# A change to a kernel

A Trainium2 kernel in raw Bass. Each change is traced through the code before it is run; then its result is given, and at the end why.

## The inputs

From the reference program:

~~~python
D_MODEL = 1024
BATCH = 1
SEQ = 512
DEPTH = 2
D_FF = 2816
EPS = 1e-6
FOURIER_GROUPS = 8
FOURIER_GROUP_DIM = 128
FOURIER_WIDTH = FOURIER_GROUPS * FOURIER_GROUP_DIM
DIL_PAIRS = ((128, 1), (512, 4), (2048, 16))
DIL_HEADS_PER_GROUP = 2
DIL_HEAD_DIM = 64
DIL_HEADS = DIL_HEADS_PER_GROUP * len(DIL_PAIRS)
DIL_WIDTH = DIL_HEADS * DIL_HEAD_DIM
DIL_OUT_WIDTH = DIL_HEADS_PER_GROUP * DIL_HEAD_DIM
DIFF_HEADS = 4
DIFF_HEAD_DIM = 64
DIFF_QK_WIDTH = DIFF_HEADS * 2 * DIFF_HEAD_DIM
DIFF_V_DIM = 2 * DIFF_HEAD_DIM
DIFF_V_WIDTH = DIFF_HEADS * DIFF_V_DIM
SUBLN_EPS = 1e-5
Q_BLOCK = 128
IN_WIDTH = FOURIER_WIDTH + 3 * DIL_WIDTH + 2 * DIFF_QK_WIDTH + DIFF_V_WIDTH
N_BRANCHES = 3
NUM_BUCKETS = 32
MAX_DISTANCE = 1024
N_BIAS_HEADS = DIL_HEADS + DIFF_HEADS
NEG_INF = -1e30
DEPTH_2 = 1
MEM_LEN = 256
ATTN_HEADS = 8
ATTN_KV_HEADS = 2
ATTN_HEAD_DIM = 64
ATTN_GROUP = ATTN_HEADS // ATTN_KV_HEADS
WINDOW = 128
ATTN_BLOCK = 128
ROPE_THETA = 10000.0
DN_HEADS = 4
def setup_inputs(seed=0):
    out = dict(first_inputs(seed))
    for name, value in second_inputs(seed + 1).items():
        if name != "x":
            out[name + "_2"] = value
    return out
def setup_inputs(seed=0):
    import zlib
    import numpy as np
    out = dict(_drawn_inputs(seed))
    spreads = {}
    factors = {'b_gate': 7.071,
     'g_dn_out_2': 4.432,
     'attn_sink_2': 8.0,
     'g_mix_post_2': 3.453,
     'g_cross_pre_2': 4.494,
     'g_mem_2': 2.917,
     'g_cross_post_2': 13.168,
     'g_ffn_pre_2': 11.047,
     'g_ffn_post_2': 22.847}
    for name, (base, spread) in spreads.items():
        noise = np.random.default_rng([zlib.crc32(name.encode()), seed]).standard_normal(out[name].shape)
        drawn = base * np.exp(spread * noise) if base else spread * noise
        out[name] = __import__('jax').numpy.asarray(drawn.astype(out[name].dtype))
    for name, factor in factors.items():
        out[name] = (out[name] * factor).astype(out[name].dtype)
    return out
~~~

## The kernel

This version passes the check below. Parts that the changes do not touch are left out, as marked.

~~~python
from contextlib import ExitStack, contextmanager
import numpy as np
import concourse.bass as bass
from concourse import mybir
F32 = mybir.dt.float32
F32R = mybir.dt.float32r
I32 = mybir.dt.int32
ALU = mybir.AluOpType
ACT = mybir.ActivationFunctionType
AX = mybir.AxisListType
ds = bass.ds
P = 128
S = 512
D = 1024
KT = D // P
# ... lines 16 to 19 left out
LAST_JOBS = 492
# ... lines 21 to 25 left out
class Count:
# ... lines 27 to 31 left out
    def now(self, key):
        value = self.n.get(key, self.first.get(key, 0))
        for reg, per in self.loops:
            if per.get(key, 0):
                value = reg * per[key] + value
        return value
    def up(self, key, by=1):
        self.n[key] = self.n.get(key, self.first.get(key, 0)) + by
        return by
    def next(self, key, by=1):
        self.up(key, by)
        return self.now(key)
    def take(self, key):
        value = self.now(key)
        self.up(key)
        return value
    @contextmanager
    def loop(self, eng, n, per):
        start = dict(self.n)
        if self.loops and self.carrier:
            eng.sem_inc(self.carrier, 1)
        with eng.Fori(0, n) as i:
            self.loops.append((i, per))
            yield i
            self.loops.pop()
        got = {k: v - start.get(k, self.first.get(k, 0)) for k, v in self.n.items()}
        got = {k: v for k, v in got.items() if v}
        assert got == {k: v for k, v in per.items() if v}, ("a loop's counts are", got, per)
        for k, v in got.items():
            self.n[k] += (n - 1) * v
LAYER_COLS = {"g_mix": 0, "g_ffn2": 8, "g_next": 16, "b_gate": 24, "subln": 48, "neg_lam": 49, "one_less": 50, "lam_init": 51, "g_square": 52}
LC = 60
TAIL = {n: 2 * LC + 8 * i for i, n in enumerate(
# ... lines 65 to 125 left out
    for kind, (at, size) in VEC.items():
# ... lines 127 to 131 left out
    for at, size in VEC.values():
# ... lines 133 to 167 left out
def build(nc, jobs, x_in, small_in, mem_in, pos_in, rel_in, lam_in, dft_in, hot_in, eye_in,
          window_in, chunk_in, swap_in, rows8_in, out):
    NJ = jobs.shape[0]
    with ExitStack() as ctx:
        def sb(name, shape, dt=F32):
            return ctx.enter_context(nc.sbuf_tensor(name, shape, dt))
        def sem(name):
            return ctx.enter_context(nc.semaphore(name))
        raw = sb("raw", [P, 2, KT * P])
        w_hi = sb("w_hi", [P, 2, KT * P], F32R)
        w_lo = sb("w_lo", [P, 2, KT * P], F32R)
        x = sb("x", [P, KT, S])
        u_hi = sb("u_hi", [P, KT, S], F32R)
        u_lo = sb("u_lo", [P, KT, S], F32R)
        m_hi = sb("m_hi", [P, KT, S], F32R)
        m_lo = sb("m_lo", [P, KT, S], F32R)
        T = sb("T", [P, 8, S])
        gr, sg, ur, hf, xsq, acc, std = (T[:, i] for i in range(7))
        rs = sb("rs", [P, S])
        ones = sb("ones", [P, P])
        pt = sb("pt", [P, 30, S])
# ... lines 189 to 198 left out
        eps = sb("eps", [P, 3])
        ex = sb("ex", [P, 7, S])
        banks = ctx.enter_context(nc.psum_tensor("ps", [P, 8, S], F32))
        ps = [banks[:, i] for i in range(8)]
        x_in_part = [sem(f"x_in_part{i}") for i in range(4)]
        raw_full = [[sem(f"raw_full{i}_half{half}") for half in range(2)] for i in range(2)]
        hi_done = [sem(f"hi_done{i}") for i in range(2)]
        job_half = [sem(f"job_half{i}") for i in range(2)]
        lo_done = [sem(f"lo_done{i}") for i in range(2)]
        job_done = [sem(f"job_done{i}") for i in range(2)]
        evac = [sem(f"evac{i}") for i in range(2)]
        names = """loaded setup_in mixer_in tile_squared par_ready vec_ready vec_stored tab_full silu_done h_done
            m_hi_done m_ready square_done acc_step u_hi_done u_ready stat_done std_done dve_step act_step
            out_done z_full z_act folded middle_full middle_copied pq_full q_copied y_done vt_full vt_done
            sc_full sc_free max_done exp_done prob_done tr_full tr_copied pv_full pv_copied ut_full
            ut_copied rows_full rows_copied mixw_exp mixw_done shares_stored shares_in oT_done total_done
            x_done tab2_in rope_full rope_done conv_done conv_silu rows_step gain_squared angles_ready
# ... lines 216 to 222 stand in the diff
         sc_full, sc_free, max_done, exp_done, prob_done, tr_full, tr_copied, pv_full, pv_copied, ut_full, ut_copied,
         rows_full, rows_copied, mixw_exp, mixw_done, shares_stored, shares_in, oT_done, total_done, x_done, tab2_in,
         rope_full, rope_done, conv_done, conv_silu, rows_step, gain_squared, angles_ready, tables_ready, tab3_in,
# ... lines 226 to 232 stand in the diff
        (rows_in, cross_full, chunk_terms, decay_done, next_ready, level_full, turn_copied, level_done, gates_done,
         values_ready, keys_ready, weights_ready, query_out, chunk_full, y_copied, outputs_done, state_done, rest_done) = [[sem(f"{n}{d}") for d in range(2)] for n in lane_names.split()]
        FIRST = {k + str(i): 1 for k in ("job", "slot", "half", "evac") for i in range(2)}
# ... lines 236 to 238 left out
        JOB = {f"{k}{s}": 1 for k in ("job", "evac") for s in range(2)}
        PJOB = {**JOB, "lo0": 2, "lo1": 2}
        AJOB = {**JOB, "raw0": 16, "raw1": 16, "slot0": 1, "slot1": 1, "half0": 1, "half1": 1}
        flat = pt[:, :, :].rearrange("p a n -> p (a n)")
        ident = eye[:, 0:P]
# ... lines 244 to 246 left out
        MIX_PART = 14
# ... lines 248 to 268 left out
        def tokens(r, row):
# ... lines 270 to 274 left out
        AQ, AK, AV, DQ, DK, DV, AB, DG, AO = 0, 4, 5, 6, 10, 14, 18, 19, 24
# ... lines 276 to 281 left out
        ktok = tabt[:, 0:4]
        chunk = tabt[:, 4:7].rearrange("p a n -> p (a n)")[:, 0:16 * P - 14 * 64]
        rows8 = pt[0:8, 28:30].rearrange("p a n -> p (a n)")
# ... lines 285 to 290 stand in the diff
        negative_g = stats[:, 160:192].rearrange("p (c r) -> p c r", c=4)
        key_gate = stats[:, 192:224].rearrange("p (c r) -> p c r", c=4)
        strip = stats[:, 256:268]
# ... lines 294 to 296 left out
        LANE = [[T[:, i] for i in range(7)], [pt[:, i] for i in range(6)] + [pt[:, 23]]]
# ... lines 298 to 310 left out
            return strip[:, 3 - h:11 - h]
        mem_squares = rs[:, :]
        beta_rows = T[0:8, 7]
# ... lines 314 to 320 stand in the diff
            i, j = f // 2, (f % 2) * 2 + t
            return pt[:, 24 + i, j * P:j * P + P]
        def value_bank(t, half):
# ... lines 324 to 330 left out
        CORNERS = (slice(0, 64), slice(64, 128))
# ... lines 332 to 365 left out
        FILL_BANK = (3, 6, 7, 3, 2, 3, 6, 7, 2, 3, 6, 7, 2, 3, 2, 6)
# ... lines 367 to 373 left out
        def _(sp):
# ... lines 375 to 377 left out
            def refill(i):
                for s in range(2):
                    for half in range(2):
                        w = half_of(half)
                        sp.wait_ge(lo_done[s], i * 2 + (half + 1))
                        sp.dma_start(raw[:, s, w], jobs[ds(i * 2 + s, 1), :, w].rearrange("o p n -> p (o n)")).then_inc(raw_full[s][half], 16)
            refill(0)
            refill(1)
            sp.wait_ge(vec_copied, 2)
            sp.dma_start(vec_dram, vec_sb).then_inc(vec_stored, 16)
            with sp.Fori(2, LANE_JOBS // 2) as i:
                refill(i)
            for d in range(2):
                sp.wait_ge(weights_ready[d], 4)
            with sp.Fori(LANE_JOBS // 2, NJ // 2) as i:
                refill(i)
            if NJ % 2:
                for half in range(2):
# ... lines 396 to 410 stand in the diff
                w = half_of(half)
                pool.tensor_tensor(w_lo[:, s, w], raw[:, s, w], w_hi[:, s, w].bitcast(F32), ALU.subtract).then_inc(lo_done[s], 1)
            for s in range(2):
                pool.sem_inc(lo_done[s], 2)
            def jobs_low(first, end):
                with pool.Fori(first, end) as i:
                    for s in range(2):
                        for half in range(2):
                            pool.wait_ge(hi_done[s], i * 2 + (half + 1))
                            low(s, half)
            def gates(d, s):
                g_row, ends = four(g_of[d]), decay_ends[d][s % 3]
                last = P - 1 if d == 0 else 0
# ... lines 424 to 490 left out
            for k in range(KT):
                if 1 <= k < 3:
                    pool.wait_ge(hi_done[0], CROSS_JOBS + k)
                    low(0, k - 1)
                pool.wait_ge(term_done, k + 1)
                pool.tensor_tensor(x[:, k], x[:, k], pt[:, k], ALU.add).then_inc(x_done, 1)
            for half in range(2):
                pool.wait_ge(hi_done[1], CROSS_JOBS + half + 1)
                low(1, half)
            jobs_low(CROSS_JOBS // 2 + 1, LAST_JOBS // 2)
# ... lines 501 to 516 stand in the diff
            for s in range(2):
                pe.sem_inc(job_done[s], 1)
                pe.sem_inc(job_half[s], 1)
            def job(s, hi, lo, ks=range(KT), ready=None, n=S, stat=False):
                pe.wait_ge(evac[s], c.take(f"evac{s}"))
                product(s, s, hi, lo, ks, ready, n, stat).then_inc(job_done[s], c.up(f"job{s}"))
                if stat is True:
                    statistic(n)
            def product(s, bank, hi, lo, ks, ready=None, n=S, stat=False):
                for k in ks:
                    if k in (0, KT // 2):
                        pe.wait_ge(lo_done[s], c.next(f"lo{s}"))
                    if ready:
                        pe.wait_ge(ready[0], ready[1] + (k + 1))
# ... lines 531 to 533 left out
                    last = pe.matmul(ps[bank][:, 0:n], w_hi[:, s, w], lo[:, k, 0:n], start=False, stop=k == ks[-1])
                    if k in (KT // 2 - 1, 0) and (k > 0 or KT // 2 - 1 not in ks) and k != ks[-1]:
                        last.then_inc(job_half[s], 1)
                    if stat == "tiles":
                        pe.wait_ge(tile_squared, c.next("tile_squared"))
# ... lines 539 to 542 left out
            def half_job(s, half, hi, lo, ready):
# ... lines 544 to 546 left out
                for k in range(half * KT // 2, (half + 1) * KT // 2):
# ... lines 548 to 552 left out
                    last = pe.matmul(ps[s][:, :], w_hi[:, s, w], lo[:, k], start=False, stop=k == KT - 1)
# ... lines 554 to 557 left out
            def part_of_job(s, hi, lo, ks, ready=None, n=KT):
                if 0 in ks:
                    pe.wait_ge(evac[s], c.take(f"evac{s}"))
                for k in ks:
                    if k in (0, KT // 2):
                        pe.wait_ge(lo_done[s], c.next(f"lo{s}"))
                    if ready:
                        pe.wait_ge(ready[0], ready[1] + (k + 1))
                    w = slice(k * P, k * P + P)
                    pe.matmul(ps[s][:, :], w_hi[:, s, w], hi[:, k], start=k == 0, stop=False)
                    pe.matmul(ps[s][:, :], w_lo[:, s, w], hi[:, k], start=False, stop=False)
                    last = pe.matmul(ps[s][:, :], w_hi[:, s, w], lo[:, k], start=False, stop=k == n - 1)
                    if k == KT // 2 - 1:
                        last.then_inc(job_half[s], 1)
                    if k == n - 1:
                        last.then_inc(job_done[s], c.up(f"job{s}"))
            def first_pair(hi, lo, n, ready):
                part_of_job(0, hi, lo, range(n - 1), ready, n)
# ... lines 576 to 581 stand in the diff
            def statistic_columns():
                pe.wait_ge(acc_step, c.next("acc", 8))
                for r in range(4):
                    mm = pe.matmul(ps[7][:, r:r + 1], acc[:, r * P:r * P + P], ones[:, 0:1], start=True, stop=True)
                mm.then_inc(stat_done, c.up("stat"))
            def rows_of_columns():
                for r in range(4):
# ... lines 589 to 608 stand in the diff
                    pe.wait_ge(z_act, c.take("z_act") - 1)
                    for part in range(4):
                        mm = pe.matmul(ps[2 + g % 2][:, part * P:part * P + P], pt[:, g, part * P:part * P + P],
                                       dft_c if part < 2 else dft_s, start=True, stop=True)
                    mm.then_inc(z_full, c.up("z_full"))
                def dilated_row(i):
                    if i >= 2:
                        pe.wait_ge(rows_copied, c.take("rows_copied"))
                    else:
                        c.up("rows_copied")
                    for r in range(4):
                        mm = pe.transpose(ps[6 if i == 1 else 7][0:2, r * P:r * P + P], (nmax if i < 3 else total)[:, i % 3, r], ident)
# ... lines 621 to 763 left out
            def mixers():
                ready = (u_ready, c.now("u"))
# ... lines 766 to 778 left out
                with c.loop(pe, 4, PJOB):
                    for s in range(2):
                        pe.wait_ge(evac[s], c.take(f"evac{s}"))
                        ready = (m_ready, c.now("m")) if s == 0 else None
# ... lines 783 to 793 left out
            def second():
                ready = (u_ready, c.now("u"))
# ... lines 796 to 828 left out
                with c.loop(pe, 2, PJOB):
                    job(0, m_hi, m_lo)
                    job(1, m_hi, m_lo)
                value_job(4)
                statistic_columns()
                value_job(5)
                rows_of_columns()
                value_job(6)
                value_job(7)
                m0 = c.now("m")
                c.up("m", 8)
# ... lines 840 to 861 stand in the diff
                    mm = pe.transpose(ps[6][:, r * P:r * P + P], pt[:, AV, r * P:r * P + P], ident)
                mm.then_inc(vt_full, c.up("vt_full"))
                part_of_job(0, u_hi, u_lo, range(4))
# ... lines 865 to 867 left out
                def scores(u):
                    j, r = divmod(u, 4)
                    pe.wait_ge(sc_free, c.take("sc_free"))
                    lo, hi = max(r - 1, 0) * P, min(r + 2, 4) * P
# ... lines 872 to 906 left out
            def key_products(i, other, ch):
                cs, bank = slice(ch * P, ch * P + P), four(ps[FILL_BANK[i]][:, :])
# ... lines 909 to 915 left out
            def delta_net():
# ... lines 917 to 937 left out
                for d in range(2):
                    cs = tokens_of(d, 0)
# ... lines 940 to 1124 left out
            def update(d, s, m):
# ... lines 1126 to 1128 left out
                if m < 6:
                    for t in range(2):
                        for p in range(2):
                            for b in range(2):
                                rows, at = CORNERS[p], (2 * b + t) * 64
# ... lines 1134 to 1209 left out
        def _(act):
# ... lines 1211 to 1215 left out
            def split(s, half):
                if half == 0:
                    act.wait_ge(raw_full[s][0], c.next(f"raw{s}", 16))
                    act.wait_ge(job_half[s], c.take(f"half{s}"))
                else:
                    act.wait_ge(raw_full[s][1], c.now(f"raw{s}"))
                    act.wait_ge(job_done[s], c.take(f"slot{s}"))
                act.activation(w_hi[:, s, half_of(half)], raw[:, s, half_of(half)], ACT.Copy).then_inc(hi_done[s], 1)
            def pump(s):
                split(s, 0)
                split(s, 1)
# ... lines 1227 to 1231 left out
                act.activation(xsq[:, 0:n], tile(x, k, n), ACT.Square, scale=weight).then_inc(square_done, c.up("square"))
                act.activation(tile(u_hi, k, n), tile(x, k, n), ACT.Copy, scale=gain).then_inc(u_hi_done, c.up("u_hi"))
# ... lines 1234 to 1236 left out
            def deviation_columns():
                act.wait_ge(stat_done, c.next("stat"))
                act.activation(std_columns, ps[7][:, 0:4], ACT.Sqrt, bias=eps[:, 0:1], scale=1.0 / D).then_inc(std_done, c.up("std"))
# ... lines 1240 to 1245 left out
                act.activation(tile(m_hi, k), hf if src is None else src, ACT.Copy).then_inc(m_hi_done, c.up("m_hi"))
# ... lines 1247 to 1253 left out
            def ffn(before, finish, pumped=False):
                for part, n in enumerate(FF_PARTS):
                    if part or not pumped:
                        pump(1)
                    if part == 0:
                        before()
                        deviation()
                    pump(0)
                    gate(gr, sg, 0, ACT.Silu)
                    with c.loop(act, n - 1, {**AJOB, "silu": 1, "h": 1, "m_hi": 1}) as i:
                        pump(1)
                        upper(i)
                        skip(1)
                        pump(0)
                        gate(gr, sg, 0, ACT.Silu)
                    c.up("m", n)
                    pump(1)
                    upper(n - 1)
                    skip(1)
                    pump(0)
                    if part < 2:
                        skip(0)
                        skip(1)
                        with c.loop(act, 3, AJOB):
                            pump(1)
                            pump(0)
                            skip(0)
                            skip(1)
                    else:
                        finish()
# ... lines 1284 to 1317 left out
                act.activation(tile(m_hi, g), T[:, 7 if g % 2 == 0 else 3], ACT.Copy).then_inc(m_hi_done, c.up("m_hi"))
# ... lines 1319 to 1394 left out
                    act.activation(tile(m_hi, 1 + h), ps[7 - h % 2][:, :], ACT.Copy, scale=subln).then_inc(m_hi_done, c.up("m_hi"))
# ... lines 1396 to 1448 left out
            def step(ins):
                ins.then_inc(act_step, c.up("act"))
                act.wait_ge(act_step, c.now("act"))
            def column(at, k):
                return small[:, at + k:at + k + 1] if isinstance(k, int) else small[:, ds(k + at, 1)]
# ... lines 1454 to 1459 left out
            def squares(s, k):
                c.up(f"job{s}")
                act.wait_ge(evac[s], c.next(f"evac{s}"))
                act.activation(xsq, tile(pt, k), ACT.Square).then_inc(square_done, c.up("square"))
            def pairs_with_squares(at):
                with c.loop(act, 4, {**AJOB, "square": 2}) as i:
                    pump(1)
                    squares(0, i * 2 + at)
                    pump(0)
                    squares(1, i * 2 + (at + 1))
            def last_squares():
                squares(0, 0)
                with c.loop(act, 2, {**AJOB, "square": 2}) as i:
                    pump(1)
                    squares(1, i * 2 + 1)
                    pump(0)
# ... lines 1476 to 1483 stand in the diff
                act.dma_start(window, window_in).then_inc(tab2_in, 16)
                act.dma_start(swap, swap_in).then_inc(tab2_in, 16)
                act.dma_start(pos_i, bass.AP(pos_in.tensor, 0, [[0, P], [1, S]])).then_inc(tab2_in, 16)
# ... lines 1487 to 1520 left out
                for k in range(KT):
                    prepare_m(k)
                    if k in (2, 4):
                        split(1, k // 2 - 1)
# ... lines 1525 to 1528 left out
                skip(1)
                cross()
# ... lines 1531 to 1553 stand in the diff
                act.activation(T[:, k], x[:, k], ACT.Square).then_inc(tile_squared, 1)
            def memory_values():
                act.wait_ge(job_done[1], c.now("job1"))
                for t in range(2):
                    for half in range(2):
                        out = pt[:, 24 + 2 * half:26 + 2 * half, :].rearrange("p i (m t n) -> p i m t n", m=2, t=2)[:, :, :, t]
                        ins = act.activation(out, value_bank(t, half)[:, :].rearrange("p (i m n) -> p i m n", i=2, m=2), ACT.Copy,
                                             scale=rs_mem_columns[:, t:t + 1])
# ... lines 1562 to 1611 left out
            def delta_net():
                def turned_out(f):
                    act.wait_ge(ut_full, c.next("ut_full"))
                    act.activation(tile(m_hi, f), ps[7 - f % 2][:, :], ACT.Copy).then_inc(m_hi_done, c.up("m_hi"))
# ... lines 1616 to 1632 left out
                def values(d, s):
                    ch = chunk_of(d, s)
                    act.wait_ge(chunk_full[d], output_count(s - 1))
                    for h in range(4):
                        ins = act.activation(four(VALUES[d])[:, h], pt[:, DV + h, tokens_of(d, s)], ACT.Copy,
                                             scale=bcol[:, ch, 4 * d + h:4 * d + h + 1])
                    ins.then_inc(values_ready[d], 1)
                def keys(d, s):
                    act.wait_ge(decay_done[d], decay_count(s))
                    act.wait_ge(chunk_full[d], state_count(s - 1))
                    for h in range(4):
                        ins = act.activation(four(KEYS[d])[:, h], ktok[:, h, tokens_of(d, s)], ACT.Copy,
                                             scale=decay_ends[d][s % 3][:, h:h + 1])
# ... lines 1646 to 1794 left out
            def cross():
# ... lines 1796 to 1798 left out
                        act.activation(tile(u_hi, 2 * h + f), ps[5 + f][:, :], ACT.Copy).then_inc(u_hi_done, c.up("u_hi"))
                for h in range(4):
                    pump(1)
                    for q2 in range(2):
                        act.wait_ge(max_done, c.next("max"))
                        for q in range(2):
                            ins = act.activation(T[:, 0, q * 256:q * 256 + 256], ps[2][:, q * 256:q * 256 + 256], ACT.Exp, scale=0.0625,
                                                 bias=stats[:, 48 + q:49 + q], accum_out=stats[:, 52 + q:53 + q])
# ... lines 1807 to 1845 left out
        def _(dve):
# ... lines 1847 to 1860 left out
            def step(ins):
                ins.then_inc(dve_step, c.up("dve"))
                dve.wait_ge(dve_step, c.now("dve"))
# ... lines 1864 to 1867 left out
                dve.tensor_tensor(acc[:, 0:n], acc[:, 0:n], xsq[:, 0:n], ALU.add).then_inc(acc_step, c.up("acc"))
# ... lines 1869 to 1902 left out
            def ffn(gain):
                reciprocal_rms()
                for part, n in enumerate(FF_PARTS):
                    with c.loop(dve, n, {**JOB, "silu": 1, "h": 1, "m_hi": 1, "m": 1}) as i:
                        ff_tile(i)
                    if part < 2:
                        with c.loop(dve, 4, JOB) as i:
                            for s in range(2):
                                residual(s, i * 2 + s, 0.5)
                    else:
                        residual_tiles(0.5, gain)
# ... lines 1914 to 1951 left out
            def dilated(g):
# ... lines 1953 to 1959 left out
                for h in range(2):
# ... lines 1961 to 1963 left out
                    if g == 0:
                        dve.memset(l[:, 0:64], -1e30)
                        dve.memset(l[:, 960:1024], -1e30)
                        for r in range(4):
                            lo, hi = (64 if r == 0 else 0), (192 if r == 3 else 256)
# ... lines 1969 to 2008 left out
            def mix_step(i):
                g = (i + 1) // 2
                dst = pt[:, MIX_PART + (g > 0)]
# ... lines 2012 to 2086 left out
            def mixers():
# ... lines 2088 to 2112 left out
                for s in range(2):
                    dve.wait_ge(evac[s], c.now(f"evac{s}"))
                def merged(m):
# ... lines 2116 to 2119 left out
                    step(dve.tensor_tensor(std, xsq, tile(pt, m + YC), ALU.mult))
                    dve.tensor_tensor(hf, hf, std, ALU.add).then_inc(h_done, c.up("h"))
                    lower(m)
                merged(0)
                with c.loop(dve, 7, {**JOB, "silu": 2, "dve": 3, "h": 1, "m_hi": 1, "m": 1}) as m:
                    scaled(0, gr)
                    scaled(1, ur)
                    merged(m + 1)
# ... lines 2128 to 2137 stand in the diff
                dve.tensor_tensor(acc, acc, xsq, ALU.add).then_inc(acc_step, c.up("acc"))
            def normed_term(k, at, gain):
                return dve.scalar_tensor_tensor(out=pt[:, k + at], in0=pt[:, k + at], scalar=column(TAIL[gain], k), in1=rs_rows[:, :],
                                                op0=ALU.mult, op1=ALU.mult).then_inc(term_done, c.up("term"))
            def normed_input(k):
                dve.scalar_tensor_tensor(out=tile(x, k), in0=tile(x, k), scalar=column(TAIL["g_final"], k), in1=rs_first[:, :],
                                         op0=ALU.mult, op1=ALU.mult).then_inc(x_done, c.up("x"))
            def kept(s, k):
                dve.wait_ge(job_done[s], c.next(f"job{s}"))
                dve.tensor_copy(tile(pt, k), ps[s][:, :]).then_inc(evac[s], c.up(f"evac{s}"))
                add_squares()
            def mixed_outputs():
# ... lines 2150 to 2155 left out
                step(dve.reciprocal(rs_first[:, :], rs_first[:, :]))
                step(dve.memset(acc, 0.0))
# ... lines 2158 to 2161 left out
                for k in (4, 6):
                    pair(k)
                for s in range(2):
# ... lines 2165 to 2173 stand in the diff
                for r in range(4):
                    dve.tensor_scalar(rs[:, r * P:r * P + P], ident, rs_columns[:, r:r + 1], None, ALU.mult).then_inc(diag_done, c.up("diag"))
                dve.wait_ge(rs_full, c.next("rs_full"))
            def second():
# ... lines 2178 to 2193 left out
                def cross_input(k):
                    dve.wait_ge(u_hi_done, c.next("u_hi"))
                    dve.scalar_tensor_tensor(out=tile(m_lo, k), in0=tile(x, k), scalar=column(TAIL["g_cross_pre"], k),
                                             in1=tile(m_hi, k).bitcast(F32), op0=ALU.mult, op1=ALU.subtract).then_inc(m_ready, c.up("m"))
                rms_columns()
                for k in range(KT + 2):
                    if k < KT:
                        normed_term(k, 0, "g_mix_post")
                    if k >= 2:
                        cross_input(k - 2)
                reciprocal_rms()
                for s in range(2):
# ... lines 2206 to 2217 stand in the diff
                        ff_tile(i)
                    if part == 0:
                        with c.loop(dve, 4, JOB) as i:
                            for s in range(2):
                                dve.wait_ge(job_done[s], c.next(f"job{s}"))
                                dve.tensor_copy(tile(pt, i * 2 + s), ps[s][:, :]).then_inc(evac[s], c.up(f"evac{s}"))
# ... lines 2224 to 2241 stand in the diff
                step(dve.tensor_copy(ang, pos_i))
                step(dve.tensor_scalar(ang, ang, small[:, INV_FREQ:INV_FREQ + 1], None, ALU.mult))
                step(dve.tensor_scalar(k, ang, float(1 / (2 * np.pi)), ROUND, ALU.mult, ALU.add))
# ... lines 2245 to 2260 left out
            def window_attention():
# ... lines 2262 to 2304 left out
                def key_share(r):
                    cs = slice(r * P, r * P + P)
# ... lines 2307 to 2310 left out
                def sums_of(chunks):
                    for ch in chunks:
                        cs = slice(ch * P, ch * P + P)
# ... lines 2314 to 2351 left out
            def convolution(i):
                src, dst = pt[:, DQ + i], T[:, 6 + i % 2]
# ... lines 2354 to 2363 left out
            def delta_net():
# ... lines 2365 to 2368 left out
                def first_decays(d):
                    g_row = four((ps[2], ps[4])[d][:, :])
                    g, dk = gcol[:, chunk_of(d, 0), 4 * d:4 * d + 4], four(decay_of[d][0])
                    ends, last = decay_ends[d][0], P - 1 if d == 0 else 0
# ... lines 2373 to 2685 left out
~~~

## The check

Each version is built for the chip and then run in the instruction-level simulator with its race detector on. The run must end, and the outputs must be finite and agree with the reference within bounds. A version can fail by a data race, a semaphore race, a deadlock, NaN or inf, wrong values, a read of memory that it has not written, or a refusal by the build. The simulator fills memory that was never written with NaN and refuses most reads of bytes that still belong to an earlier tile.

## Change 1, to the kernel above

~~~diff
--- before.py
+++ after.py
@@ -216,7 +216,7 @@
             tables_ready tab3_in row_terms row_exps rows_stored pool_step vm_done diag_done rs_full
             inner_loops logits_ready lam_done vec_copied term_done x_added x_summed x_copied x_kept
             key_squared key_sums bc_full bc_read columns_ready fill_full fill_copied mem_loaded
-            input_squared input_added mem_squared mem_added query_norms"""
+            input_squared input_added mem_squared mem_added query_norms tokens_full tokens_kept"""
         (loaded, setup_in, mixer_in, tile_squared, par_ready, vec_ready, vec_stored, tab_full, silu_done, h_done,
          m_hi_done, m_ready, square_done, acc_step, u_hi_done, u_ready, stat_done, std_done, dve_step, act_step,
          out_done, z_full, z_act, folded, middle_full, middle_copied, pq_full, q_copied, y_done, vt_full, vt_done,
@@ -226,7 +226,7 @@
          row_terms, row_exps, rows_stored, pool_step, vm_done, diag_done, rs_full, inner_loops, logits_ready, lam_done,
          vec_copied, term_done, x_added, x_summed, x_copied, x_kept, key_squared, key_sums, bc_full, bc_read,
          columns_ready, fill_full, fill_copied, mem_loaded, input_squared, input_added, mem_squared, mem_added,
-         query_norms) = [sem(n) for n in names.split()]
+         query_norms, tokens_full, tokens_kept) = [sem(n) for n in names.split()]
         lane_names = """rows_in cross_full chunk_terms decay_done next_ready level_full turn_copied level_done
             gates_done values_ready keys_ready weights_ready query_out chunk_full y_copied outputs_done
             state_done rest_done"""
@@ -285,6 +285,7 @@
         neg_sink = stats[:, 400:408]
         std_columns, rs_columns = stats[:, 392:396], stats[:, 396:400]
         rs_rows = ps[2]
+        token_columns = ps[6]
         rs_mem_columns = stats[:, 408:410]
         gcol = stats[:, 96:128].rearrange("p (c r) -> p c r", c=4)
         bcol = stats[:, 128:160].rearrange("p (c r) -> p c r", c=4)
@@ -314,7 +315,15 @@
         g_rows = pt[0:8, AB]
         TILE_OF = (AK, AQ, AQ + 1, AQ + 2, AQ + 3, AV, DQ, DQ + 1)
         POOL_SUMS, PE_SUMS = (0, 2, 4, 6), (1, 3, 5)
-        sum_bank = {1: 3, 3: 4, 5: 5}
+        sum_bank = [{1: 7, 3: 0, 5: 1}, {1: 3, 3: 4, 5: 2}]
+        def sum_half(k, t):
+            return ps[sum_bank[t][k]][:, t * 256:t * 256 + 256]
+        def token_half(t):
+            return slice(t * 256, t * 256 + 256)
+        def half_bank(s, t):
+            return s + 3 * t
+        half_rows = [ps[2], ps[5]]
+        HALF_TILES = [(k, t) for t in range(2) for k in range(KT)]
         def inverse_sums(u):
             return stats[:, 56 + 2 * (u % 3):58 + 2 * (u % 3)]
         def vm(f, t):
@@ -396,15 +405,16 @@
                     w = half_of(half)
                     sp.wait_ge(lo_done[0], NJ // 2 * 2 + half + 1)
                     sp.dma_start(raw[:, 0, w], jobs[NJ - 1, :, w]).then_inc(raw_full[0][half], 16)
-            for k in range(KT):
-                if k in POOL_SUMS:
-                    sp.wait_ge(x_added, POOL_SUMS.index(k) + 1)
-                elif k in PE_SUMS:
-                    sp.wait_ge(x_copied, PE_SUMS.index(k) + 1)
-                else:
-                    sp.wait_ge(x_kept, 1)
-                sp.dma_start(out[:, k], x[:, k]).then_inc(out_done, 16)
-            sp.wait_ge(out_done, 16 * KT)
+            for t in range(2):
+                for k in range(KT):
+                    if k in POOL_SUMS:
+                        sp.wait_ge(x_added, 4 * t + POOL_SUMS.index(k) + 1)
+                    elif k in PE_SUMS:
+                        sp.wait_ge(x_copied, 3 * t + PE_SUMS.index(k) + 1)
+                    else:
+                        sp.wait_ge(x_kept, t + 1)
+                    sp.dma_start(out[:, k, token_half(t)], x[:, k, token_half(t)]).then_inc(out_done, 16)
+            sp.wait_ge(out_done, 32 * KT)
         @block.gpsimd
         def _(pool):
             def low(s, half):
@@ -501,16 +511,19 @@
             for half in range(2):
                 pool.wait_ge(hi_done[0], LAST_JOBS + half + 1)
                 low(0, half)
-            for k in range(KT):
-                pool.wait_ge(term_done, KT + k + 1)
-                pool.tensor_tensor(x[:, k], x[:, k], pt[:, 8 + k], ALU.add).then_inc(x_done, 1)
-            for half in range(2):
-                pool.wait_ge(hi_done[1], LAST_JOBS + half + 1)
-                low(1, half)
+            for n, (k, t) in enumerate(HALF_TILES):
+                pool.wait_ge(term_done, KT + n + 1)
+                cs = token_half(t)
+                pool.tensor_tensor(x[:, k, cs], x[:, k, cs], pt[:, 8 + k, cs], ALU.add).then_inc(x_done, 1)
+                if n in (3, 7):
+                    pool.wait_ge(hi_done[1], LAST_JOBS + n // 4 + 1)
+                    low(1, n // 4)
             jobs_low(LAST_JOBS // 2 + 1, NJ // 2)
-            for k in POOL_SUMS:
-                pool.wait_ge(term_done, 2 * KT + k + 1)
-                pool.tensor_tensor(x[:, k], x[:, k], pt[:, k], ALU.add).then_inc(x_added, 1)
+            for n, (k, t) in enumerate(HALF_TILES):
+                if k in POOL_SUMS:
+                    pool.wait_ge(term_done, 3 * KT + n + 1)
+                    cs = token_half(t)
+                    pool.tensor_tensor(x[:, k, cs], x[:, k, cs], pt[:, k, cs], ALU.add).then_inc(x_added, 1)
         @block.tensor
         def _(pe):
             c = Count(FIRST)
@@ -576,6 +589,48 @@
                 part_of_job(1, hi, lo, range(KT // 2), ready, n)
                 part_of_job(0, hi, lo, range(n - 1, n), ready, n)
                 part_of_job(1, hi, lo, range(KT // 2, n), ready, n)
+            def job_of_tokens(s, t, hi, lo, bank, ready=None, stat=False, between=None):
+                cs, out_half = token_half(t), ps[bank][:, token_half(t)]
+                if t == 0:
+                    pe.wait_ge(evac[s], c.take(f"evac{s}"))
+                for k in range(KT):
+                    if t == 0 and k in (0, KT // 2):
+                        pe.wait_ge(lo_done[s], c.next(f"lo{s}"))
+                    if ready:
+                        pe.wait_ge(ready[0], ready[1] + KT * t + k + 1)
+                    w = slice(k * P, k * P + P)
+                    pe.matmul(out_half, w_hi[:, s, w], hi[:, k, cs], start=k == 0, stop=False)
+                    pe.matmul(out_half, w_lo[:, s, w], hi[:, k, cs], start=False, stop=False)
+                    last = pe.matmul(out_half, w_hi[:, s, w], lo[:, k, cs], start=False, stop=k == KT - 1)
+                    if k == KT - 1:
+                        if t == 0:
+                            last.then_inc(tokens_full, 1)
+                        else:
+                            last.then_inc(job_done[s], c.up(f"job{s}"))
+                    elif t == 1 and k == KT // 2 - 1:
+                        last.then_inc(job_half[s], 1)
+                    if stat:
+                        pe.wait_ge(tile_squared, c.next("tile_squared"))
+                        mm = pe.matmul(ps[7][:, cs], ones[:, :], T[:, k, cs], start=k == 0, stop=k == KT - 1)
+                        if t == 1 and k == KT - 1:
+                            mm.then_inc(stat_done, c.up("stat"))
+                    if between and between[0] == k:
+                        between[1](between[2])
+            def last_pair(hi, lo):
+                for s in range(2):
+                    job_of_tokens(s, 0, hi, lo, half_bank(s, 0))
+                job_of_tokens(0, 1, hi, lo, half_bank(0, 1), between=(5, columns_of_tokens, 0))
+                job_of_tokens(1, 1, hi, lo, half_bank(1, 1), between=(4, rows_of_tokens, 0))
+            def columns_of_tokens(t):
+                pe.wait_ge(acc_step, c.next("acc", 2 if t else 8))
+                for r in (2 * t, 2 * t + 1):
+                    mm = pe.matmul(token_columns[:, r:r + 1], acc[:, r * P:r * P + P], ones[:, 0:1], start=True, stop=True)
+                mm.then_inc(stat_done, c.up("stat"))
+            def rows_of_tokens(t):
+                for r in (2 * t, 2 * t + 1):
+                    pe.wait_ge(diag_done, c.next("diag"))
+                    mm = pe.matmul(half_rows[t][:, r * P:r * P + P], ones[:, :], rs[:, r * P:r * P + P], start=True, stop=True)
+                mm.then_inc(rs_full, c.up("rs_full"))
             def statistic(n=S):
                 pe.wait_ge(acc_step, c.next("acc", 8))
                 pe.matmul(ps[7][:, 0:n], ones[:, :], acc[:, 0:n], start=True, stop=True).then_inc(stat_done, c.up("stat"))
@@ -589,20 +644,27 @@
                     pe.wait_ge(diag_done, c.next("diag"))
                     mm = pe.matmul(rs_rows[:, r * P:r * P + P], ones[:, :], rs[:, r * P:r * P + P], start=True, stop=True)
                 mm.then_inc(rs_full, c.up("rs_full"))
-            def ffn(stat=True):
+            def ffn(by_tokens=False):
                 ready = (u_ready, c.now("u"))
-                c.up("u", 8)
+                c.up("u", 16 if by_tokens else 8)
                 for part, n in enumerate(FF_PARTS):
-                    if part == 0:
-                        job(0, u_hi, u_lo, ready=ready, stat=stat)
+                    if part == 0 and by_tokens:
+                        columns_of_tokens(1)
+                        for t in range(2):
+                            job_of_tokens(0, t, u_hi, u_lo, 0, ready, True, (3, rows_of_tokens, 1) if t == 0 else None)
+                            job_of_tokens(1, t, u_hi, u_lo, 1)
+                    elif part == 0:
+                        job(0, u_hi, u_lo, ready=ready, stat=True)
                         job(1, u_hi, u_lo)
                     with c.loop(pe, n - (part == 0), PJOB):
                         job(0, u_hi, u_lo)
                         job(1, u_hi, u_lo)
                     first_pair(m_hi, m_lo, n, (m_ready, c.now("m")))
-                    with c.loop(pe, 3, PJOB):
+                    with c.loop(pe, 2 if by_tokens and part == 2 else 3, PJOB):
                         job(0, m_hi, m_lo, range(n))
                         job(1, m_hi, m_lo, range(n))
+                    if by_tokens and part == 2:
+                        last_pair(m_hi, m_lo)
                     c.up("m", n)
             def fourier():
                 def along_channels(g):
@@ -840,22 +902,28 @@
                 job(0, m_hi, m_lo, ready=(m_ready, m0), stat="tiles")
                 job(1, m_hi, m_lo)
                 cross()
-                with c.loop(pe, 3, PJOB):
+                with c.loop(pe, 2, PJOB):
                     job(0, u_hi, u_lo)
                     job(1, u_hi, u_lo)
-                statistic_columns()
-                rows_of_columns()
-                ffn("tiles")
-                def old(k):
-                    pe.matmul(ps[sum_bank[k]][:, :], ident, x[:, k], start=True, stop=False)
-                old(1)
-                old(3)
-                statistic_columns()
-                old(5)
-                rows_of_columns()
+                last_pair(u_hi, u_lo)
+                ffn(by_tokens=True)
+                def old(k, t):
+                    pe.matmul(sum_half(k, t), ident, x[:, k, token_half(t)], start=True, stop=False)
+                def summed(k, t):
+                    pe.wait_ge(term_done, (3 + t) * KT + k + 1)
+                    pe.matmul(sum_half(k, t), ident, pt[:, k, token_half(t)], start=False, stop=True).then_inc(x_summed, 1)
+                pe.wait_ge(tokens_kept, 4)
                 for k in PE_SUMS:
-                    pe.wait_ge(term_done, 2 * KT + k + 1)
-                    pe.matmul(ps[sum_bank[k]][:, :], ident, pt[:, k], start=False, stop=True).then_inc(x_summed, 1)
+                    old(k, 0)
+                columns_of_tokens(1)
+                for k in PE_SUMS:
+                    summed(k, 0)
+                rows_of_tokens(1)
+                pe.wait_ge(term_done, 4 * KT)
+                for k in PE_SUMS:
+                    old(k, 1)
+                for k in PE_SUMS:
+                    summed(k, 1)
             def window_attention():
                 pe.wait_ge(vt_done, c.take("vt_done"))
                 for r in range(4):
@@ -1476,8 +1544,22 @@
                     squares(0, i * 2 + 2)
                 pump(1)
                 squares(1, 5)
-                squares(0, 6)
-                squares(1, 7)
+                for s in range(2):
+                    squares_of_tokens(s, 6 + s, 0)
+                deviation_of_tokens(0)
+                for s in range(2):
+                    squares_of_tokens(s, 6 + s, 1)
+            def squares_of_tokens(s, k, t):
+                if t == 0:
+                    act.wait_ge(tokens_kept, c.next("kept"))
+                else:
+                    c.up(f"job{s}")
+                    act.wait_ge(evac[s], c.next(f"evac{s}"))
+                act.activation(xsq[:, token_half(t)], pt[:, k, token_half(t)], ACT.Square).then_inc(square_done, c.up("square"))
+            def deviation_of_tokens(t):
+                act.wait_ge(stat_done, c.next("stat"))
+                cs = slice(2 * t, 2 * t + 2)
+                act.activation(std_columns[:, cs], token_columns[:, cs], ACT.Sqrt, bias=eps[:, 0:1], scale=1.0 / D).then_inc(std_done, c.up("std"))
             def second():
                 c.up("u", U_BEFORE)
                 c.up("acc", ACC_BEFORE)
@@ -1531,23 +1613,35 @@
                 squares(0, 8)
                 pump(0)
                 squares(1, 9)
-                with c.loop(act, 3, {**AJOB, "square": 2}) as i:
+                with c.loop(act, 2, {**AJOB, "square": 2}) as i:
                     pump(1)
                     squares(0, i * 2 + 10)
                     pump(0)
                     squares(1, i * 2 + 11)
-                deviation_columns()
-                for k in range(KT):
-                    prepare_tile(k, "g_ffn_pre")
-                ffn(lambda: None, last_squares)
-                deviation_columns()
-                for n, k in enumerate(PE_SUMS):
+                pump(1)
+                for s in range(2):
+                    squares_of_tokens(s, 14 + s, 0)
+                split(0, 0)
+                deviation_of_tokens(0)
+                split(0, 1)
+                squares_of_tokens(0, 14, 1)
+                split(1, 0)
+                squares_of_tokens(1, 15, 1)
+                for n, (k, t) in enumerate(HALF_TILES):
+                    prepare_tokens(k, t, "g_ffn_pre")
+                    if n == 1:
+                        deviation_of_tokens(1)
+                        split(1, 1)
+                ffn(lambda: None, last_squares, pumped=True)
+                deviation_of_tokens(1)
+                for n, (k, t) in enumerate([(k, t) for t in range(2) for k in PE_SUMS]):
                     act.wait_ge(x_summed, n + 1)
-                    act.activation(x[:, k], ps[sum_bank[k]][:, :], ACT.Copy).then_inc(x_copied, 1)
-            def prepare_tile(k, gain):
+                    act.activation(x[:, k, token_half(t)], sum_half(k, t), ACT.Copy).then_inc(x_copied, 1)
+            def prepare_tokens(k, t, gain):
+                cs = token_half(t)
                 act.wait_ge(x_done, c.next("x"))
-                act.activation(u_hi[:, k], x[:, k], ACT.Copy, scale=column(TAIL[gain], k)).then_inc(u_hi_done, c.up("u_hi"))
-                act.activation(T[:, k], x[:, k], ACT.Square).then_inc(tile_squared, 1)
+                act.activation(u_hi[:, k, cs], x[:, k, cs], ACT.Copy, scale=column(TAIL[gain], k)).then_inc(u_hi_done, c.up("u_hi"))
+                act.activation(T[:, k, cs], x[:, k, cs], ACT.Square).then_inc(tile_squared, 1)
             def prepare_m(k):
                 act.wait_ge(x_done, c.next("x"))
                 act.activation(m_hi[:, k], x[:, k], ACT.Copy, scale=column(TAIL["g_cross_pre"], k)).then_inc(u_hi_done, c.up("u_hi"))
@@ -2128,10 +2222,51 @@
                 residual_tiles(1.0, LAYER_COLS["g_ffn2"])
             def column(at, k):
                 return small[:, at + k:at + k + 1] if isinstance(k, int) else small[:, ds(k + at, 1)]
-            def lower_tile(k, gain):
+            def lower_tokens(k, t, gain):
+                cs = token_half(t)
                 dve.wait_ge(u_hi_done, c.next("u_hi"))
-                dve.scalar_tensor_tensor(out=u_lo[:, k], in0=x[:, k], scalar=column(TAIL[gain], k), in1=u_hi[:, k].bitcast(F32),
+                dve.scalar_tensor_tensor(out=u_lo[:, k, cs], in0=x[:, k, cs], scalar=column(TAIL[gain], k), in1=u_hi[:, k, cs].bitcast(F32),
                                          op0=ALU.mult, op1=ALU.subtract).then_inc(u_ready, c.up("u"))
+            def term_of_tokens(k, t, at, gain):
+                cs = token_half(t)
+                dve.scalar_tensor_tensor(out=pt[:, k + at, cs], in0=pt[:, k + at, cs], scalar=column(TAIL[gain], k), in1=half_rows[t][:, cs],
+                                         op0=ALU.mult, op1=ALU.mult).then_inc(term_done, c.up("term"))
+            def keep_tokens(s, t, dst, added):
+                cs, kept_half = token_half(t), ps[half_bank(s, t)][:, token_half(t)]
+                if t == 0:
+                    dve.wait_ge(tokens_full, c.next("tokens"))
+                else:
+                    dve.wait_ge(job_done[s], c.next(f"job{s}"))
+                if added:
+                    ins = dve.tensor_tensor(dst[:, cs], dst[:, cs], kept_half, ALU.add)
+                else:
+                    ins = dve.tensor_copy(dst[:, cs], kept_half)
+                if t == 0:
+                    ins.then_inc(tokens_kept, c.up("kept"))
+                else:
+                    ins.then_inc(evac[s], c.up(f"evac{s}"))
+            def add_token_squares(t):
+                dve.wait_ge(square_done, c.next("square"))
+                dve.wait_ge(acc_step, c.now("acc"))
+                cs = token_half(t)
+                dve.tensor_tensor(acc[:, cs], acc[:, cs], xsq[:, cs], ALU.add).then_inc(acc_step, c.up("acc"))
+            def rms_of_tokens(t):
+                dve.wait_ge(std_done, c.next("std"))
+                step(dve.reciprocal(rs_columns[:, 2 * t:2 * t + 2], std_columns[:, 2 * t:2 * t + 2]))
+                for r in (2 * t, 2 * t + 1):
+                    dve.tensor_scalar(rs[:, r * P:r * P + P], ident, rs_columns[:, r:r + 1], None, ALU.mult).then_inc(diag_done, c.up("diag"))
+            def last_pair(at, added, gain):
+                for s in range(2):
+                    keep_tokens(s, 0, pt[:, at + 6 + s], added)
+                    add_token_squares(0)
+                rms_of_tokens(0)
+                keep_tokens(0, 1, pt[:, at + 6], added)
+                add_token_squares(1)
+                dve.wait_ge(rs_full, c.next("rs_full"))
+                term_of_tokens(0, 0, at, gain)
+                keep_tokens(1, 1, pt[:, at + 7], added)
+                term_of_tokens(1, 0, at, gain)
+                add_token_squares(1)
             def add_squares():
                 dve.wait_ge(square_done, c.next("square"))
                 dve.wait_ge(acc_step, c.now("acc"))
@@ -2165,9 +2300,10 @@
                     c.up(f"job{s}", 2)
             def cross_outputs():
                 step(dve.memset(acc, 0.0))
-                with c.loop(dve, 4, {**JOB, "square": 2, "acc": 2}) as i:
+                with c.loop(dve, 3, {**JOB, "square": 2, "acc": 2}) as i:
                     for s in range(2):
                         kept(s, i * 2 + (s + 8))
+                last_pair(8, False, "g_cross_post")
             def rms_columns():
                 dve.wait_ge(std_done, c.next("std"))
                 step(dve.reciprocal(rs_columns, std_columns))
@@ -2206,12 +2342,14 @@
                     scaled(s, pt[:, s])
                 cross()
                 cross_outputs()
-                rms_columns()
-                for k in range(KT + 2):
-                    if k < KT:
-                        normed_term(k, 8, "g_cross_post")
-                    if k >= 2:
-                        lower_tile(k - 2, "g_ffn_pre")
+                for n in range(2, len(HALF_TILES) + 2):
+                    if n < len(HALF_TILES):
+                        if n == KT:
+                            dve.wait_ge(rs_full, c.next("rs_full"))
+                        term_of_tokens(*HALF_TILES[n], 8, "g_cross_post")
+                    lower_tokens(*HALF_TILES[n - 2], "g_ffn_pre")
+                    if n == 4:
+                        rms_of_tokens(1)
                 reciprocal_rms()
                 for part, n in enumerate(FF_PARTS):
                     with c.loop(dve, n, {**JOB, "silu": 1, "h": 1, "m_hi": 1, "m": 1}) as i:
@@ -2224,18 +2362,26 @@
                     if part == 2:
                         step(dve.memset(acc, 0.0))
                     if part:
-                        with c.loop(dve, 4, JOB if part == 1 else {**JOB, "square": 2, "acc": 2}) as i:
+                        with c.loop(dve, 5 - part, JOB if part == 1 else {**JOB, "square": 2, "acc": 2}) as i:
                             for s in range(2):
                                 dve.wait_ge(job_done[s], c.next(f"job{s}"))
                                 dst = tile(pt, i * 2 + s)
                                 dve.tensor_tensor(dst, dst, ps[s][:, :], ALU.add).then_inc(evac[s], c.up(f"evac{s}"))
                                 if part == 2:
                                     add_squares()
-                rms_columns()
-                for k in range(KT):
-                    normed_term(k, 0, "g_ffn_post")
-                dve.wait_ge(term_done, c.now("term"))
-                dve.tensor_tensor(x[:, KT - 1], x[:, KT - 1], pt[:, KT - 1], ALU.add).then_inc(x_kept, 1)
+                last_pair(0, True, "g_ffn_post")
+                for n, (k, t) in enumerate(HALF_TILES):
+                    if n < 2:
+                        continue
+                    if n == KT:
+                        dve.wait_ge(rs_full, c.next("rs_full"))
+                    term_of_tokens(k, t, 0, "g_ffn_post")
+                    if n == 4:
+                        rms_of_tokens(1)
+                    if k == KT - 1:
+                        cs = token_half(t)
+                        dve.wait_ge(term_done, c.now("term"))
+                        dve.tensor_tensor(x[:, k, cs], x[:, k, cs], pt[:, k, cs], ALU.add).then_inc(x_kept, 1)
             def angles():
                 ang, k, a, b = T[:, 0], T[:, 1], T[:, 2], T[:, 3]
                 dve.wait_ge(tab2_in, 64)
~~~

### Trace

1. The hunks in order.
   - Semaphores `tokens_full` and `tokens_kept` are added to the string and the tuple.
   - `token_columns = ps[6]` is added.
   - `sum_bank` becomes one table per half. `half_bank(s, t) = s + 3 * t` gives banks 0, 1, 3, 4. `half_rows` is banks 2 and 5. `HALF_TILES` has 16 entries, t outermost.
   - SP stores `x` to `out` by halves, and `out_done` ends at 256.
   - Pool adds half tiles, with `low(1, 0)` and `low(1, 1)` after n = 3 and n = 7.
   - PE gains `job_of_tokens`, `last_pair`, `columns_of_tokens`, `rows_of_tokens`, `ffn(by_tokens)` and a new tail.
   - ACT gains half squares, half deviations, `prepare_tokens` and a pumped `ffn`.
   - DVE gains `keep_tokens`, `term_of_tokens`, `last_pair`, half lowering and a new tail.

2. Does the cross pair start safely? After the loop of 2 pairs, PE runs (s=0,t=0) into bank 0 and (1,0) into bank 1, each after `evac[s]`. It then runs (0,1) into bank 3 and (1,1) into bank 4. `tokens_full` goes to 1, then 2. DVE waits `c.next("tokens")` = 1, then 2, and copies banks 0 and 1. Those two waits match their producers.

3. Is there a cycle in the cross pair?
   - `columns_of_tokens(0)` sits after k=5 of (0,1) and needs 8 acc steps. Three DVE loop trips give 6, and the two `add_token_squares(0)` give 8. These depend only on `tokens_full` 1 and 2 and on ACT squares through `tokens_kept` 1 and 2, all earlier.
   - ACT's `split(0, 0)` needs `job_half[0]`, raised at k=3 of (0,1), before k=5.
   - `deviation_of_tokens(0)` needs the columns. DVE's `rms_of_tokens(0)` then raises `diag_done`, which PE needs after k=4 of (1,1).
   - `split(0, 1)` needs `job_done[0]`, at the end of (0,1). `split(1, 0)` needs k=3 of (1,1).
   No cycle appears.

4. Next, the entry to the FFN.
   - PE waits acc + 2, which comes from the two `add_token_squares(1)`. ACT prepares n=0 and n=1, then takes `deviation_of_tokens(1)`.
   - DVE at n=4 has lowered tiles 0, 1 and 2, then waits `std_done`. PE at k=3 needs `u_ready` + 4, which DVE makes at n=5, after that wait. `std_done` depends on the columns, which PE issued before the job, so this moves.
   - `rows_of_tokens(1)` comes after k=3, and DVE waits `rs_full` at n=8.
   It closes.

5. `acc` is `T[:, 5]` and `xsq` is `T[:, 4]`; does `prepare_tokens` overwrite them early? T[:,5,0:256] is squared at n=5, after `stat_done` for t=0. T[:,5,256:512] comes at n=13, after ACT passed `deviation_of_tokens(1)`, so PE's read of `acc` has completed. T[:,4,256:512] comes later than the same wait. Both are ordered.

6. Are the term counts right? Mix terms give 8, and the cross terms give 16 more, the first two from `last_pair`. Pool's first group waits `KT + n + 1` = 9 to 24 and its last group `3 * KT + n + 1` = 25 to 40. PE's `summed` waits `(3 + t) * KT + k + 1`, which is 26, 28, 30 for t=0 and 34, 36, 38 for t=1. These match the order of `HALF_TILES`.

7. Do the weight loads still pair up? Pool waits `hi_done[1]` at 493 after n=3 and at 494 after n=7. ACT's `split(1, 0)` precedes all prepares. `split(1, 1)` follows the second prepare and a deviation that needs no Pool `low`. `jobs_low` resumes at the next pair. The pairing holds.

8. Every increment of `tokens_full` comes from `if t == 0: last.then_inc(tokens_full, 1)` at k = KT − 1, inside `job_of_tokens`, whoever calls it. The cross `last_pair` raises it to 1 and 2. Then `ffn(by_tokens=True)` at part 0 runs `for t in range(2): job_of_tokens(0, t, ...); job_of_tokens(1, t, ...)`. Its t=0 calls raise it to 3 and 4. The FFN `last_pair` raises it to 5 and 6.

9. Does DVE account for 3 and 4? The only consumer is `keep_tokens`: `dve.wait_ge(tokens_full, c.next("tokens"))`. The key is new, and the changed FFN loops do not advance it; part 0 goes through `ff_tile`, which the diff leaves alone. `Count.up` starts an unknown key from `self.first.get(key, 0)`. So the cross waits are 1 and 2, and those of `last_pair(0, True, "g_ffn_post")` are 3 and 4. Both were met by the first half jobs of FFN part 0.

10. Does something else order the final read? FFN part 2:
   - PE runs `first_pair`, a loop of 2, then `last_pair`. DVE runs `5 - part` = 3 trips.
   - After trip 3, DVE has released `evac[0]` and `evac[1]` and added its squares. PE's (0,0) job waits only on `evac[0]` and streams 24 matmuls into `ps[0][:, 0:256]`.
   - DVE, with no effective wait, runs `tensor_tensor(dst[:, cs], dst[:, cs], kept_half, ALU.add)` from the same bytes. The next read, bank 1, is likewise gated by a value already reached.
   - `add_token_squares(0)` waits on ACT's square, which waits `tokens_kept` 3, raised by the same early DVE read. It cannot delay that read until the matmuls finish.
   - `job_done[0]` is first awaited at `keep_tokens(0, 1, ...)`, which is after both reads.

11. The Trainium skill's PSUM page says engines must be kept apart by bank and quadrant with semaphores, and that a TensorE write beside a VectorE read of one bank collides. Here nothing orders PE's writes of bank 0 before DVE's read, on any schedule. Besides the overlap, DVE may add the previous job's sum, giving wrong values, but the unordered access comes first.

12. Is this instead a semaphore race? All increments of `tokens_full` come from PE's matmuls, which that skill's TensorE page says complete in program order. The value 3 is always met by one particular increment, just the wrong one, so the semaphore itself is unambiguous.

13. The remaining tail is brief. `pe.wait_ge(tokens_kept, 4)` guards banks 0 and 1 for `old(3, 0)` and `old(5, 0)`, and `term_done` at `4 * KT` guards t=1. SP's counts `4t+…`, `3t+…` and `t+1` match their producers. `out_done` 32·8 equals 16 DMAs of 16.

14. The counts elsewhere close. The one break is certain: the second `last_pair` on DVE waits 3 and 4 where its producers give 5 and 6. The forecast is a race report between PE's matmuls into bank 0, then bank 1, and DVE's additions from those banks.

Verdict before the run: it fails with a data race (chance of passing: 4 in 100).

### Result

The version failed with a data race.

~~~text
PsumBankConflict: PSUM bank conflict (core 0): DVE READ(ps) and the earlier PE WRITE(ps) both use PSUM bank 0, partitions 0-31, and nothing orders them: the earlier instruction is PE instruction #15287 and engine DVE is only synchronized with PE instructions through #15263.
Prior Instruction I-8519 :  PE Matmult out=[dt.float32@ps_set:[[4096, 128], [1, 256]]] in=[dt.float32r@m_lo_set+3584:[[4096, 128], [1, 256]], dt.float32r@w_hi_set+896:[[2048, 128], [1, 128]]] start_tensor_calc=False stop_tensor_calc=True tile_size=(128, 128) tile_position=(0, 0)  update:S[tokens_full]++1
Current Instruction I-15523 : DVE TensorTensor wait:S[tokens_full]>=3 out=[dt.float32@pt_set+3072:[[15360, 128], [1, 256]]] in=[dt.float32@pt_set+3072:[[15360, 128], [1, 256]], dt.float32@ps_set:[[4096, 128], [1, 256]]] op=AluOpType.add  update:S[tokens_kept]++1
~~~

## Trying a fix

Step 9 found it: the printed `S[tokens_full]>=3` is met by FFN part 0, leaving I-15523's bank 0 read unordered after PE #15287 (known only through #15263). DVE must count those two increments, making its waits 5 and 6; no other printed consumer reads `tokens_full`.

~~~diff
--- before.py
+++ after.py
@@ -2370,4 +2370,5 @@
                                 if part == 2:
                                     add_squares()
+                c.up("tokens", 2)
                 last_pair(0, True, "g_ffn_post")
                 for n, (k, t) in enumerate(HALF_TILES):
~~~

The FFN waits become 5 and 6, raised by the final matmuls into banks 0 and 1. PE raises all six in order, and neither producer needs these DVE reads, so no cycle or semaphore race follows. The main risk is the tail, not reached before: banks 7, 0, 1, then 3, 4, 2 are reused, but `tokens_kept` 4 and `term_done` 32 cover the printed readers. Left-out helpers leave some doubt. Chance of passing: 88 in 100.

The patched version passed the check.

The run confirms that waits of 5 and 6 order both DVE additions, and that the tail, which the first run never reached, shows no second fault in this check; the patched version was not run on a chip. The patch cures the fault and gives up no overlap or part of the change. The literal 2 must still follow the number of t = 0 jobs that FFN part 0 runs.

## Why change 1 failed

A counting wait orders a read only after the increment that brings the count to its value, so DVE's key must advance for every increment that PE makes, waited for or not. Before the change these lines used `ps[s]` behind `job_done[s]`, which both engines counted for each job.

By the Trainium skill's PSUM page, a TensorE write beside a VectorE read of one bank and quadrant raises PSUM_COLLISION with mostly wrong data. Even without a collision, a DVE read that comes before the half job's last matmul adds an old or partial sum. A chip is harmed (not run).

The trace in hindsight. The forecast before the first run was right. Steps 8 to 10 decided it, and the message confirms the wait value and the bank; its gap of 24 between the two PE numbers equals the 8 · 3 matmuls of one half job.

Two details are false. Step 6 has Pool's last group waiting "25 to 40". With `if k in POOL_SUMS` only even n wait, so the values are the odd ones from 25 to 39; nothing rests on it. Step 10 says that PE's (0,0) job "waits only on `evac[0]`". With t == 0 it also waits on `lo_done[0]` at k = 0 and k = 4. Those waits are on Pool's increments and do not hold DVE's read, so the conclusion stands.

The patched version changes only DVE's count before its second `last_pair`. The cross pair, the splits, the entry to the FFN and the tail counts are as in the change, so its pass in the simulator agrees with steps 2 to 5, 7 and 13.

To carry over. When a helper that increments a semaphore has more than one caller, number its increments over all callers in program order and compare each consumer's wait value with the increment it is meant to follow. A value reached too early hangs nothing, and it orders the read only after an earlier increment, not after the one that it is meant to follow.
